# A change to a kernel

A Trainium2 kernel in raw Bass. Each change is traced through the code before it is run; then its result is given, and at the end why.

## The inputs

From the reference program:

~~~python
D_MODEL = 1024
BATCH = 1
SEQ = 1024
DEPTH = 1
CTX_LEN = 256
GRID_W = 64
D_MIX = D_MODEL
HEAD_DIM = 64
D_ATTN = D_MIX // 2
N_Q_HEADS = D_ATTN // HEAD_DIM
N_KV_HEADS = 2
Q_PER_KV = N_Q_HEADS // N_KV_HEADS
D_KV = N_KV_HEADS * HEAD_DIM
D_LRU = D_MIX - D_ATTN
LRU_BLOCKS = 8
LRU_BLOCK = D_LRU // LRU_BLOCKS
CONV_W = 4
CONV_PAD_LEFT = 2
RG_C = 8.0
ROPE_THETA = 10000.0
ROPE_FREQS = HEAD_DIM // 4
Q_BLOCK = 128
D_IN = D_ATTN + 2 * D_KV + 2 * D_LRU
PEER_HEADS = 8
PEER_NKEYS = 128
PEER_N = PEER_NKEYS * PEER_NKEYS
PEER_DKEY = 256
PEER_TOPK = 16
PEER_CHUNK = 128
N_MOD = 6
EPS = 1e-6
kernel_name = "hybrid_rglru_gqa_peer_prefix_dit"
_drawn_inputs = setup_inputs
def setup_inputs(seed: int = 0) -> dict:
    key = jax.random.key(seed)
    ks = jax.random.split(key, 26)
    f32 = jnp.float32
    def nrm(k, shape, scale):
        return jax.random.normal(k, shape, f32) * scale
    def gain(k, n):
        return 1.0 + 0.02 * jax.random.normal(k, (DEPTH, n), f32)
    a0 = jax.random.uniform(ks[25], (DEPTH, 2, D_LRU), f32, 0.9, 0.999)
    rg_lambda = jnp.log(a0) - jnp.log1p(-a0)
    return {
        "x": nrm(ks[0], (BATCH, SEQ, D_MODEL), 1.0),
        "c": nrm(ks[1], (BATCH, D_MODEL), 1.0),
        "ctx": nrm(ks[2], (BATCH, CTX_LEN, D_MODEL), 1.0),
        "c_ctx": nrm(ks[3], (D_MODEL,), 1.0),
        "w_mod": nrm(ks[4], (DEPTH, D_MODEL, N_MOD * D_MODEL), 0.5 * D_MODEL ** -0.5),
        "b_mod": nrm(ks[5], (DEPTH, N_MOD * D_MODEL), 0.01),
        "g_pre_mix": gain(ks[6], D_MODEL),
        "g_post_mix": gain(ks[7], D_MODEL),
        "g_pre_ffn": gain(ks[8], D_MODEL),
        "g_post_ffn": gain(ks[9], D_MODEL),
        "w_in": nrm(ks[10], (DEPTH, D_MODEL, D_IN), D_MODEL ** -0.5),
        "q_norm_g": gain(ks[11], HEAD_DIM),
        "k_norm_g": gain(ks[12], HEAD_DIM),
        "conv_w": nrm(ks[13], (DEPTH, CONV_W, D_LRU), CONV_W ** -0.5),
        "conv_b": nrm(ks[14], (DEPTH, D_LRU), 0.01),
        "rg_wa": nrm(ks[15], (DEPTH, 2, LRU_BLOCKS, LRU_BLOCK, LRU_BLOCK), LRU_BLOCK ** -0.5),
        "rg_ba": nrm(ks[16], (DEPTH, 2, D_LRU), 0.01),
        "rg_wi": nrm(ks[17], (DEPTH, 2, LRU_BLOCKS, LRU_BLOCK, LRU_BLOCK), LRU_BLOCK ** -0.5),
        "rg_bi": nrm(ks[18], (DEPTH, 2, D_LRU), 0.01),
        "rg_lambda": rg_lambda,
        "w_out": nrm(ks[19], (DEPTH, D_MIX, D_MODEL), D_MIX ** -0.5),
        "peer_wq": nrm(ks[20], (DEPTH, D_MODEL, PEER_HEADS * PEER_DKEY), D_MODEL ** -0.5),
        "peer_subkeys": nrm(ks[21], (DEPTH, PEER_HEADS, 2, PEER_NKEYS, PEER_DKEY // 2), (PEER_DKEY // 2) ** -0.5),
        "peer_u": nrm(ks[22], (DEPTH, PEER_N, D_MODEL), D_MODEL ** -0.5),
        "peer_v": nrm(ks[23], (DEPTH, PEER_N, D_MODEL), D_MODEL ** -0.5),
    }
def setup_inputs(seed=0):
    import zlib
    import numpy as np
    out = dict(_drawn_inputs(seed))
    spreads = {}
    factors = {'g_post_ffn': 8.0, 'q_norm_g': 8.0, 'k_norm_g': 8.0, 'rg_ba': 8.0, 'rg_bi': 6.926}
    for name, (base, spread) in spreads.items():
        noise = np.random.default_rng([zlib.crc32(name.encode()), seed]).standard_normal(out[name].shape)
        drawn = base * np.exp(spread * noise) if base else spread * noise
        out[name] = __import__('jax').numpy.asarray(drawn.astype(out[name].dtype))
    for name, factor in factors.items():
        out[name] = (out[name] * factor).astype(out[name].dtype)
    return out
~~~

## The kernel

This version passes the check below. Parts that the changes do not touch are left out, as marked.

~~~python
from contextlib import ExitStack
import numpy as np
import concourse.bass as bass
from concourse import mybir
ALU = mybir.AluOpType
ACT = mybir.ActivationFunctionType
AX = mybir.AxisListType.X
F32 = mybir.dt.float32
U32 = mybir.dt.uint32
P = 128
D = 1024
KT = D // P
SEQ, CTX = 1024, 256
GRID_W = 64
NX, NC_ = SEQ // P, CTX // P
NTOK = NX + NC_
HD = 64
NQ, NKV = 8, 2
D_ATTN = NQ * HD
D_KV = NKV * HD
D_LRU = 512
LF = D_LRU // P
D_IN = D_ATTN + 2 * D_KV + 2 * D_LRU
QKV = D_ATTN + 2 * D_KV
CONV_W, PADL = 4, 2
GAP = 3
# ... lines 27 to 30 left out
PH, NK, DK = 8, 128, 128
TOPK = 16
SLOTS = PH * TOPK
HALF_SLOTS = SLOTS // 2
# ... lines 35 to 37 left out
NEG = -3.0e38
# ... lines 39 to 44 left out
TOP_AT = (SLOTS + 4, SLOTS + 49)
TOP_EVERY = 8
LAST_SIM = 44
HEAD_START = (5, 7)
# ... lines 49 to 54 left out
class Chain:
    def __init__(self, eng, sem):
        self.eng, self.sem, self.base, self.k = eng, sem, 0, 0
    def step(self, ins):
        self.k += 1
        return ins.then_inc(self.sem, 1)
    def sync(self):
        self.eng.wait_ge(self.sem, self.base + self.k)
    def link(self, ins):
        self.step(ins)
        self.sync()
    def link_alone(self, ins, passed):
        self.link(ins)
        self.eng.sem_inc(passed, 1)
# ... lines 69 to 75 left out
def layer(nc, t):
    with ExitStack() as ctx:
# ... lines 78 to 81 left out
        ident = sb("ident", [P, P])
        wbig = sb("wbig", [P, KT * 2048])
        w_in = wbig[:, 0:KT * D_IN].rearrange("p (t n) -> p t n", t=KT)
# ... lines 85 to 88 left out
        rows = sb("rows", [P, D])
        G1, A2, B2, G2 = (32 * i for i in range(4))
        modc = sb("modc", [P, 4, KT])
        gcol = sb("gcol", [P, KT])
# ... lines 93 to 103 left out
        def view(n, *dims):
            assert at[0] + n <= ARENA, at[0] + n
            a = arena[:, at[0]:at[0] + n]
            at[0] += n
            if dims:
                names = "abcd"[:len(dims)]
                a = a.rearrange("p (%s) -> p %s" % (" ".join(names), " ".join(names)),
                                **dict(zip(names, dims)))
            return a
        XL = view(LF * XLW, LF, XLW)
        Z = view(LF * SEQ, LF, SEQ)
        lru_at = at[0]
        xp = view(2 * D, 2, D)
        hT = view(KT * 2 * P, KT, 2 * P)
        cosr = view(NTOK * HD, NTOK, HD)
        sinr = view(NTOK * HD, NTOK, HD)
        tabs = view(4 * NTOK * HD, 4, NTOK, HD)
        gq = view(2 * HD, 2, HD)
# ... lines 122 to 126 left out
        junk = view(D)
# ... lines 128 to 130 left out
        hf = view(LW)
        hb = view(LW)
        bd = view(16 * P, 16, P)
        ones = view(P)
        csil = view(2 * KT, 2, KT)
# ... lines 136 to 143 stand in the diff
        bmodl = wbig[:, 3 * 4096:3 * 4096 + 3 * 512].rearrange("p (i n) -> p i n", i=3)
        silb = wbig[:, 14336:14336 + KT * P].rearrange("p (t n) -> p t n", t=KT)
        at[0] = 0
        ring = view(RING * D, RING, D)
        wo = view(KT * D, KT, D)
        pr = view(KEYS)
        pT = view(KEYS, NTOK, P)
# ... lines 151 to 153 left out
        xm_new, xm_cur, hx_new, hx_cur = (view(D) for _ in range(4))
        mix = pr[:, 0:D]
        sq = pT.rearrange("p t n -> p (t n)")[:, 0:D]
        hxT = view(KT * P, KT, P)
        sc = view(8 * NK, 8, NK)
        diag = view(DIAGS * P, DIAGS, P)
        ff = hxT.rearrange("p t n -> p (t n)")
        act_, gx, wt, gate, top = (view(SLOTS) for _ in range(5))
        idxf = gx
# ... lines 163 to 169 stand in the diff
        q_tok = pr[:, 0:D]
        q_T = pT[:, 0:8, :]
        oneh = mix.rearrange("p (h k a) -> p h k a", h=4, k=TOPK)
        ixu = sb("ixu", [P, PH, 2, TOPK], U32)
        posu = sb("posu", [P, PH, TOPK], U32)
# ... lines 175 to 178 left out
        def bank(b, n=1):
            return psum[:, 512 * b:512 * (b + n)]
        q_scr = nc.dram_tensor("q_scr", (NX, P, 4 * P), F32, kind="Internal").ap()
        l_scr = nc.dram_tensor("l_scr", (LF, P, SEQ), F32, kind="Internal").ap()
        S = {n: sem(n) for n in (
# ... lines 184 to 190 stand in the diff
            "z_tanh", "z_in", "lam_abs", "lam_exp", "lruk_ready",
            "wq_loaded", "wo_loaded", "q_loaded", "l_loaded", "xc_loaded",
            "scores_ready", "negmax_ready", "probs_ready", "probs_normed", "pt_ready", "pt_out",
            "pv_ready", "att_ready", "out_half", "mix_sq", "mix_var", "mix_sd", "xm_ready", "xm_sq",
            "xm_var", "xm_sd", "hx_ready", "hxT_ready", "hxT_even", "hxT_odd", "q_ready", "q_out",
            "qT_ready", "qT_even", "qT_odd", "s_ready", "s_even", "s_odd", "gate_in", "gate_exp", "top_passed", "idx_ready",
            "xm_moved", "idx_taken", "u_opened", "v_opened", "u_used", "v_used", "vv_used", "gelu_in", "gelu_tanh", "w_ready", "diag_ready",
            "ffn_ready", "ffn_sq", "ffn_var", "ffn_sd", "ffn_read", "out_ready", "out_stored")}
        got = [sem(f"got{r}") for r in range(RING)]
        block = ctx.enter_context(nc.Block())
        @block.sync
# ... lines 202 to 222 stand in the diff
                sp.dma_start(rows[g:g + 1, :], t[name]).then_inc(S["gains_loaded"], 16)
            sp.dma_start(skT[:], t["subkeys"]).then_inc(S["sub_loaded"], 16)
            sp.wait_ge(S["bd_zeroed"], 2)
            for d in range(2):
# ... lines 227 to 231 left out
            with sp.Fori(1, NTOK // 2) as m:
                sp.wait_ge(S["xT_ready"], m)
                sp.dma_start(xp, t["xin"][bass.ds(m * 2, 2)].rearrange("t p d -> p t d"))\
                    .then_inc(S["x_loaded"], 16)
            sp.wait_ge(S["qkv_ready"], NTOK)
            sp.wait_ge(S["lru_ready"], LF * NTOK // 2)
            sp.wait_ge(S["z_ready"], LF * NX // 2)
            def late_block(n):
                if n >= 7:
                    sp.wait_ge(S["wm_used"], n - 2)
                sp.dma_start(wml[:, n % 3, :, :], wmv[:, :, 512 * n:512 * n + 512])\
                    .then_inc(S["wml_loaded%d" % (n % 3)], 16)
                sp.dma_start(bmodl[0:1, n % 3, :], t["b_mod"][:, 512 * n:512 * n + 512])\
                    .then_inc(S["wml_loaded%d" % (n % 3)], 16)
# ... lines 246 to 266 left out
            def store(c):
# ... lines 268 to 271 left out
                sp.sem_inc(S["ff_free"], 1)
            sp.sem_inc(S["ff_free"], 1)
# ... lines 274 to 277 left out
            sp.wait_ge(S["wm_used"], 12)
# ... lines 279 to 292 left out
        def _(pool):
# ... lines 294 to 297 left out
            nc.gpsimd.memset(ones, 1.0).then_inc(S["consts_made"], 1)
            nc.gpsimd.iota(iota16[:, :], pattern=[[1, TOPK]], base=0, channel_multiplier=0,
                           allow_small_or_imprecise_dtypes=True).then_inc(S["consts_made"], 1)
            pool.wait_ge(S["modc_ready"], 1)
            pool.wait_ge(S["wm_used"], 4)
            nc.gpsimd.memset(XL, 0.0).then_inc(S["bd_zeroed"], 1)
            nc.gpsimd.memset(bd, 0.0).then_inc(S["bd_zeroed"], 1)
            pool.sem_inc(S["q_free"], 1)
            with pool.Fori(0, NX) as x:
                pool.wait_ge(S["q_staged"], x + 1)
                pool.sem_inc(S["q_opened"], 1)
# ... lines 309 to 311 left out
                pool.sem_inc(S["q_free"], 1)
            pool.sem_inc(S["v_used"], len(V_PE))
            pool.sem_inc(S["vv_used"], len(V_VEC))
# ... lines 315 to 321 left out
            def gather(table, idx, j, r):
                pool.indirect_dma_start(ring[:, r, :], None, t[table],
                                        bass.IndirectOffsetOnAxis(idx[:, j:j + 1], 0)).then_inc(got[r], 16)
            with pool.Fori(0, NX) as c:
                ch.enter(c, 3)
                for j in range(SLOTS):
                    if j % HALF_SLOTS == 0:
                        i = j // HALF_SLOTS
                        pool.wait_ge(S["idx_ready"], 2 * c + i + 1)
                        pool.sem_inc(S["u_opened"], 1)
                        half = slice(j, j + HALF_SLOTS)
                        ch.link(nc.gpsimd.tensor_copy(idx_u[:, half], idx_new[:, half]))
                        pool.sem_inc(S["idx_taken"], 1)
# ... lines 335 to 338 left out
                    pool.sem_inc(S["u_opened"], 1)
                    gather("u", idx_u, j, j % RING)
                v_free(c, V_PE[-1])
                pool.sem_inc(S["v_opened"], 1)
                v_free(c, V_VEC[-1])
                pool.sem_inc(S["v_opened"], 1)
                ch.link(nc.gpsimd.tensor_copy(idx_v[:, :], idx_u[:, :]))
                for j in range(SLOTS):
# ... lines 347 to 350 left out
                    pool.sem_inc(S["v_opened"], 1)
                    gather("v", idx_v, j, j % RING)
            ch.leave(NX)
        def wait(eng, name, val):
            if isinstance(val, int) and val <= 0:
                return
            eng.wait_ge(S[name], val)
        @block.scalar
        def _(act):
# ... lines 360 to 363 left out
            def x_norm(m):
                act.wait_ge(S["x_loaded"], 16 * m + 16)
                ch.link(A(junk, xp[:, 0, :], ACT.Square, accum_out=small[:, 0:1]))
                A(junk, xp[:, 1, :], ACT.Square, accum_out=small[:, 1:2]).then_inc(S["x_sq"], 1)
                act.wait_ge(S["x_var"], m + 1)
                A(small[:, 2:4], small[:, 2:4], ACT.Sqrt).then_inc(S["x_sd"], 1)
            def x_mod(m, latent):
                sc_, sh_ = (0, 1) if latent else (2, 3)
                act.wait_ge(S["xT_ready"], m + 1)
# ... lines 373 to 375 left out
                ins.then_inc(S["hT_act"], 1)
            def pair(m, latent, more):
                lo = 0 if latent else D_ATTN
                for tt in range(2):
                    n = 2 * m + tt
                    act.wait_ge(S["qkv_ready"], n + 1)
                    wait(act, "rot_ready", n)
                    A(swp[:, lo:640], psum[:, 2048 + lo:2048 + 640], ACT.Square).then_inc(S["qk_sq"], 1)
                    act.wait_ge(S["qk_var"], n + 1)
                    A(small[:, 16 + lo // HD:26], small[:, 16 + lo // HD:26], ACT.Sqrt).then_inc(S["qk_sd"], 1)
                    if tt == 0 or latent:
                        for f in range(LF):
                            if tt == 0:
                                act.wait_ge(S["lru_ready"], LF * m + f + 1)
                                dst = XL[:, f, bass.ds(m * 256 + (PADL + GAP), 256)] if latent \
                                    else XL[:, f, PADL:PADL + CTX]
                            else:
                                act.wait_ge(S["z_ready"], LF * m - LF + f + 1)
                                dst = Z[:, f, bass.ds(m * 256 - 256, 256)]
                            A(dst, bank(6 + f % 2)[:, 0:256], ACT.Copy).then_inc(S["lz_out"], 1)
                    if latent:
                        act.wait_ge(S["qkT_ready"], n + 1)
                        act.wait_ge(S["q_free"], n - 1)
                        A(qst, bank(4), ACT.Copy).then_inc(S["q_staged"], 1)
                    if tt == 0 and more:
# ... lines 401 to 410 stand in the diff
                ch.enter(m - 1, 1)
                pair(m, True, True)
            ch.leave(NTOK // 2 - 2)
            pair(NTOK // 2 - 1, True, False)
# ... lines 415 to 417 left out
            def lru_gates(k):
                f, d = k // 2, k % 2
                act.wait_ge(S["gates_ready"], k + 1)
                wait(act, "lru_used", k - 1)
                kcol = lruk[:, LF * d + f:LF * d + f + 1]
                A(tr[:, d], psum[:, 0:LW], ACT.Tanh, scale=0.5, bias=lrub[:, d, 0, f:f + 1]).then_inc(S["gates_out"], 1)
                A(ti[:, d], psum[:, 1536:1536 + LW], ACT.Tanh, scale=0.5, bias=lrub[:, d, 1, f:f + 1])\
                    .then_inc(S["gates_out"], 1)
                act.wait_ge(S["gates_out"], 2 * k + 2)
                ch.link(A(av[:, d], tr[:, d], ACT.Exp, scale=kcol, bias=kcol))
                A(tr[:, d], tr[:, d], ACT.Tanh, scale=kcol, bias=kcol).then_inc(S["lru_a"], 1)
# ... lines 429 to 441 left out
            def probs(n, h):
                a, b = 44 + h % 2, 46 + h % 2
                act.wait_ge(S["negmax_ready"], n * NQ + h + 1)
                wait(act, "pt_ready", n * ATT_T + 3 * h)
# ... lines 446 to 459 left out
            def post(n, step, i):
                if (step, i) == ("out", 1):
                    act.wait_ge(S["out_half"], 2 * n + 2)
                    wait(act, "idx_ready", 2 * n)
                    A(sq, psum[:, 0:D], ACT.Square, accum_out=small[:, 48:49]).then_inc(S["mix_sq"], 1)
# ... lines 465 to 471 left out
                elif step == "hxT":
                    act.wait_ge(S["hxT_ready"], n + 1)
                    wait(act, "ff_free", n)
                    A(hxT[:, 4:8, :], bank(4), ACT.Copy).then_inc(S["hxT_odd"], 1)
                elif step == "q":
                    act.wait_ge(S["q_ready"], 4 * n + i + 1)
                    A(q_tok[:, 512 * (i % 2):512 * (i % 2) + 512], bank(i % 2), ACT.Copy).then_inc(S["q_out"], 1)
                elif step == "qT":
                    act.wait_ge(S["qT_ready"], 2 * n + i + 1)
                    A(q_T[:, 4:8, :], bank(4), ACT.Copy).then_inc(S["qT_odd"], 1)
                elif step == "s":
                    act.wait_ge(S["s_ready"], 2 * n + i + 1)
                    wait(act, "sc_used", 2 * n + i)
                    A(sc[:, 4:8, :], bank(5), ACT.Copy).then_inc(S["s_odd"], 1)
# ... lines 486 to 512 left out
            with act.Fori(0, NX - 1) as c:
# ... lines 514 to 516 left out
                for step in AFTER[:-1]:
                    post(c + 1, *step)
# ... lines 519 to 529 left out
        def _(dve):
            ch = Chain(dve, S["vec_chain"])
            V = nc.vector
            dve.sem_inc(S["ffn_read"], 1)
            dve.wait_ge(S["tanh_c"], 1)
            dve.wait_ge(S["consts_made"], 2)
            ch.link(V.scalar_tensor_tensor(csil, csil, 1.0, ccol, ALU.add, ALU.mult))
            ch.link(V.tensor_scalar(csil, csil, 0.5, None, ALU.mult))
            ch.link(V.tensor_copy(sil2, csil.rearrange("p i t -> p t i")))
# ... lines 539 to 580 stand in the diff
                ch.sync()
                dve.sem_inc(S["x_var"], 1)
                dve.wait_ge(S["x_sd"], m + 1)
                ch.link(V.reciprocal(small[:, 4:6], small[:, 2:4]))
                ch.step(V.tensor_scalar(xp[:, 0, :], xp[:, 0, :], small[:, 4:5], None, ALU.mult))
                V.tensor_scalar(xp[:, 1, :], xp[:, 1, :], small[:, 5:6], None, ALU.mult)\
                    .then_inc(S["xn_ready"], 1)
            def x_mod(m, latent):
                sc_, sh_ = (0, 1) if latent else (2, 3)
                dve.wait_ge(S["xT_first"], m + 1)
                for kt in range(KT):
                    ins = V.tensor_scalar(hT[:, kt, 0:P], psum[:, kt * P:(kt + 1) * P],
                                          modc[:, sc_, kt:kt + 1], modc[:, sh_, kt:kt + 1], ALU.mult, ALU.add)
                ins.then_inc(S["hT_vec"], 1)
            def pair(m, latent, more):
                h0 = 0 if latent else NQ
                lo = h0 * HD
                for tt in range(2):
                    n = 2 * m + tt
                    dve.wait_ge(S["qk_sq"], n + 1)
                    ch.step(V.tensor_copy(v[:, bass.ds(n, 1), :].rearrange("p o d -> p (o d)"),
                                          psum[:, 2048 + 640:2048 + 768]))
                    ch.link(V.tensor_reduce(small[:, 16 + h0:26],
                                            swp[:, lo:640].rearrange("p (h d) -> p h d", d=HD), AX, ALU.add))
                    ch.link(V.tensor_scalar(small[:, 16 + h0:26], small[:, 16 + h0:26], 1.0 / HD, EPS,
                                            ALU.mult, ALU.add))
                    dve.sem_inc(S["qk_var"], 1)
# ... lines 608 to 614 left out
                    wait(dve, "qkT_ready", n)
                    parts = [(1, NQ, 10)] + ([(0, 0, NQ)] if latent else [])
                    for i, a, b in parts:
                        k_ = b - a
                        tab = tabs[:, 2 * i + 1, bass.ds(n, 1), :].rearrange("p o d -> p (o d)")
                        for hf_ in range(2):
# ... lines 621 to 624 left out
                            ch.step(V.tensor_tensor(half_of(swp[:, a * HD:b * HD], hf_),
                                                    half_of(qk[:, a * HD:b * HD], 1 - hf_),
                                                    tb.unsqueeze(1).broadcast_to([P, k_, 2, 16]), ALU.mult))
                    ch.sync()
                    for i, a, b in parts:
                        k_ = b - a
                        q3 = qk[:, a * HD:b * HD].rearrange("p (h d) -> p h d", d=HD)
                        cs = tabs[:, 2 * i, bass.ds(n, 1), :].rearrange("p o d -> p (o d)")
                        ch.step(V.tensor_tensor(q3, q3, cs.unsqueeze(1).broadcast_to([P, k_, HD]), ALU.mult))
                    ch.sync()
                    if latent:
                        ch.step(V.tensor_tensor(rot[:, 0:D_ATTN], qk[:, 0:D_ATTN], swp[:, 0:D_ATTN], ALU.add))
                    for dup in range(2):
                        ch.step(V.tensor_tensor(
                            rot[:, 512:768].rearrange("p (k u d) -> p k u d", k=2, u=2)[:, :, dup, :],
                            qk[:, 512:640].rearrange("p (k d) -> p k d", k=2),
                            swp[:, 512:640].rearrange("p (k d) -> p k d", k=2), ALU.add))
                    ch.sync()
                    dve.sem_inc(S["rot_ready"], 1)
                    dve.wait_ge(S["qkT_ready"], n + 1)
                    V.tensor_copy(kT[:, :, bass.ds(n * P, P)],
                                  bank(5)[:, 0:2 * P].rearrange("p (k n) -> p k n", k=2)).then_inc(S["k_staged"], 1)
                    if tt == 0 and more:
                        x_norm(m + 1)
# ... lines 649 to 654 stand in the diff
                ch.enter(m - 1, PAIR_STEPS)
                pair(m, True, True)
            ch.leave(NTOK // 2 - 2)
            pair(NTOK // 2 - 1, True, False)
            dve.wait_ge(S["lruw_loaded"], 16 * 4)
# ... lines 660 to 662 left out
            ch.step(V.tensor_scalar(lb, lb, 0.5, None, ALU.mult))
            dve.wait_ge(S["lam_exp"], 1)
            ch.link(V.tensor_scalar(lt[:, 2, :], lt[:, 1, :], 2.0, None, ALU.add))
# ... lines 666 to 669 left out
            for k in range(15, 1, -2):
                ch.link(V.scalar_tensor_tensor(lt[:, 3, :], lt[:, 3, :], 1.0 / k, lt[:, 2, :], ALU.add, ALU.mult))
            ch.link(V.scalar_tensor_tensor(lt[:, 3, :], lt[:, 3, :], 1.0, lt[:, 1, :], ALU.add, ALU.mult))
            ch.link(V.tensor_scalar(lt[:, 4, :], lamf, -1.0, 0.0, ALU.mult, ALU.max))
            ch.link(V.scalar_tensor_tensor(lt[:, 4, :], lt[:, 3, :], 2.0, lt[:, 4, :], ALU.mult, ALU.add))
            ch.link(V.tensor_scalar(lruk[:, :], lt[:, 4, :], -RG_C / 2, None, ALU.mult))
            dve.sem_inc(S["lruk_ready"], 1)
            lx = slice(CTX + GAP, LW)
            dve.wait_ge(S["lz_out"], LF + 2 * LF * (NTOK // 2 - 1))
            def conv(f):
# ... lines 680 to 684 left out
                dve.sem_inc(S["conv_done"], 1)
            conv(0)
            dve.wait_ge(S["qkv_ready"], NTOK)
            dve.wait_ge(S["z_ready"], LF * NX // 2)
            V.tensor_copy(silb, csil[:, 0, :].unsqueeze(2).broadcast_to([P, KT, P])).then_inc(S["silb_ready"], 1)
            dve.wait_ge(S["q_stored"], 16 * NX)
            for f in range(LF):
# ... lines 692 to 700 left out
                for d in range(2):
# ... lines 702 to 704 left out
                    if d == 0:
                        ch.step(V.memset(a_[:, CTX:CTX + GAP], 1.0))
                        ch.link(V.memset(b_[:, CTX:CTX + GAP], 0.0))
                        wait(dve, "lru_stored", 16 * f)
                        ch.link(V.tensor_tensor_scan(hf, a_, b_, 0.0, ALU.mult, ALU.add))
                        dve.sem_inc(S["lru_used"], 1)
                    else:
                        ch.link(V.tensor_tensor_scan(hb[:, 0:CTX][:, ::-1], a_[:, 0:CTX][:, ::-1],
                                                     b_[:, 0:CTX][:, ::-1], 0.0, ALU.mult, ALU.add))
                        ch.link(V.tensor_tensor_scan(hb[:, lx][:, ::-1], a_[:, lx][:, ::-1], b_[:, lx][:, ::-1],
                                                     hb[:, 0:1], ALU.mult, ALU.add))
                zf, zt = Z[:, f, :], tr[:, 1, 0:SEQ]
                ch.link(V.tensor_tensor(zt, zf, zf, ALU.mult))
                ch.link(V.tensor_scalar(zt, zt, GELU_C, 1.0, ALU.mult, ALU.add))
                V.tensor_tensor(zt, zt, zf, ALU.mult).then_inc(S["z_in"], 1)
                ch.link(V.tensor_tensor(hf[:, lx], hf[:, lx], hb[:, lx], ALU.add))
                ch.link(V.scalar_tensor_tensor(hf[:, lx], hf[:, lx], 0.5, zf, ALU.mult, ALU.mult))
                if f == 0:
                    dve.wait_ge(S["gains_loaded"], 64)
                mod_row(4 + 2 * f)
                dve.wait_ge(S["z_tanh"], f + 1)
                ch.link(V.scalar_tensor_tensor(hf[:, lx], zt, 1.0, hf[:, lx], ALU.add, ALU.mult))
# ... lines 727 to 733 stand in the diff
                ch.link(V.tensor_reduce(small[:, a:a + 1], psum[:, 0:KEYS], AX, ALU.max))
                V.tensor_scalar(small[:, a:a + 1], small[:, a:a + 1], -HD ** -0.5, None, ALU.mult)\
                    .then_inc(S["negmax_ready"], 1)
            def att_step(n, h):
# ... lines 738 to 742 left out
                    negmax(n, h + 1)
            def root(count, at_, sq, var, sd):
                dve.wait_ge(S[sq], count)
                V.tensor_scalar(small[:, at_ + 1:at_ + 2], small[:, at_:at_ + 1], 1.0 / D, EPS,
# ... lines 747 to 759 stand in the diff
                    dve.sem_inc(S["top_passed"], 1)
# ... lines 761 to 777 stand in the diff
                ch.step(V.tensor_scalar(pabu[:, 0], posu[:, hs, :], 4, None, ALU.logical_shift_right))
                ch.link(V.tensor_scalar(pabu[:, 1], posu[:, hs, :], 15, None, ALU.bitwise_and))
                for p_ in range(2):
                    fill(TOP_AT[u] + TOP_EVERY * 4 + 3 * p_)
                    ch.link(V.tensor_tensor(
                        oneh.rearrange("p h k a -> p (h k) a"),
                        pabu[:, p_].rearrange("p h k -> p (h k)").unsqueeze(2).broadcast_to([P, 4 * TOPK, TOPK]),
                        iota16[:, :].unsqueeze(1).broadcast_to([P, 4 * TOPK, TOPK]), ALU.is_equal))
                    ch.link(V.tensor_tensor(oneh, oneh, ixu[:, hs, p_, :].unsqueeze(2)
                                            .broadcast_to([P, 4, TOPK, TOPK]), ALU.mult))
                    ch.link(V.tensor_reduce(selv[:, p_], oneh, AX, ALU.add))
                fill(TOP_AT[u] + TOP_EVERY * 4 + 6)
                wait(dve, "idx_taken", 2 * n - 1 + u)
                ch.link(V.scalar_tensor_tensor(idxf[:, 64 * u:64 * u + 64],
                                               selv[:, 0].rearrange("p h k -> p (h k)"), float(NK),
                                               selv[:, 1].rearrange("p h k -> p (h k)"), ALU.mult, ALU.add))
                ch.link(V.tensor_copy(idx_new[:, 64 * u:64 * u + 64], idxf[:, 64 * u:64 * u + 64]))
                dve.sem_inc(S["idx_ready"], 1)
            def post(n, fill):
                first = isinstance(n, int)
                fill(MIX_AT)
                root(n + 1, 48, "mix_sq", "mix_var", "mix_sd")
                dve.wait_ge(S["g1_ready"], n + 1)
                ch.link(V.scalar_tensor_tensor(mix, mix, small[:, 50:51], bank(2, 2), ALU.mult, ALU.mult))
                dve.wait_ge(S["xc_loaded"], 16 * n + 16)
                ch.link(V.tensor_tensor(xm_new, xm_new, mix, ALU.add))
                dve.sem_inc(S["xm_ready"], 1)
# ... lines 805 to 810 left out
                dve.sem_inc(S["hx_ready"], 1)
                fill(HXT_AT)
                dve.wait_ge(S["hxT_ready"], n + 1)
                wait(dve, "ff_free", n)
                V.tensor_copy(hxT[:, 0:4, :], bank(3)).then_inc(S["hxT_even"], 1)
                def open_half(u):
                    fill(QT_AT[u])
                    dve.wait_ge(S["qT_ready"], 2 * n + u + 1)
                    V.tensor_copy(q_T[:, 0:4, :], bank(3)).then_inc(S["qT_even"], 1)
                open_half(0)
                for u in range(2):
# ... lines 822 to 824 left out
                    dve.sem_inc(S["s_even"], 1)
# ... lines 826 to 828 left out
                    dve.sem_inc(S["top_passed"], 1)
# ... lines 830 to 840 left out
            def move():
                ch.step(V.tensor_copy(xm_cur, xm_new))
                ch.link(V.tensor_copy(hx_cur, hx_new))
                dve.sem_inc(S["xm_moved"], 1)
# ... lines 845 to 850 left out
            def weights(c):
# ... lines 852 to 859 left out
                dve.sem_inc(S["w_ready"], 1)
            def v_slots(c, lo, hi):
                for j in range(lo, hi):
# ... lines 863 to 870 left out
                    else:
                        ins = V.scalar_tensor_tensor(vacc, ring[:, r, :], wt[:, j:j + 1], vacc, ALU.mult, ALU.add)
                    ins.then_inc(S["vv_used"], 1)
            def finish(c, between):
# ... lines 875 to 877 left out
                dve.sem_inc(S["ffn_read"], 1)
                dve.sem_inc(S["ffn_ready"], 1)
# ... lines 880 to 884 left out
                dve.sem_inc(S["out_ready"], 1)
# ... lines 886 to 889 left out
            def begin(upto):
                hi = min(upto - TOP_AT[1], HEAD_START[1])
# ... lines 892 to 897 left out
            with dve.Fori(0, NX - 1) as c:
                ch.enter(c, CHUNK_STEPS)
                done = [HEAD_START[1]]
                def fill(upto):
                    lo, hi = done[0], min(upto, 2 * SLOTS)
                    if hi <= lo:
                        return
                    u_slots(c, lo, min(hi, SLOTS), hx_cur)
                    if lo < SLOTS <= hi:
                        weights(c)
                    v_slots(c, max(lo - SLOTS, 0), hi - SLOTS)
                    done[0] = hi
                negmax(c + 1, 0)
                for h in range(NQ):
                    fill(HEADS_AT + PER_HEAD * h)
                    att_step(c + 1, h)
                post(c + 1, fill)
                fill(2 * SLOTS)
# ... lines 916 to 922 left out
            v_slots(NX - 1, 0, SLOTS)
            finish(NX - 1, lambda: None)
        @block.tensor
        def _(pe):
# ... lines 927 to 956 stand in the diff
                    for kt in range(KT):
                        ins = T(psum[:, tt * D + kt * P:tt * D + (kt + 1) * P], xp[:, tt, kt * P:(kt + 1) * P],
                                ident[:, :])
                    ins.then_inc(S["xT_ready" if tt else "xT_first"], 1)
            def pair(m, latent, more):
                pe.wait_ge(S["hT_vec"], m + 1)
                out_before = LF + 2 * LF * (m - 1)
                for tt in range(2):
                    n = 2 * m + tt
                    toks = slice(tt * P, tt * P + P)
                    wait(pe, "k_staged", n)
                    if latent:
                        if tt:
                            pe.wait_ge(S["q_staged"], n - 2)
                        for kt in range(KT):
                            M(bank(4), lhsT=hT[:, kt, toks], rhs=w_in[:, kt, 0:512], start=(kt == 0), stop=(kt == KT - 1))
                    for kt in range(KT):
                        ins = M(bank(5)[:, 0:256], lhsT=hT[:, kt, toks], rhs=w_in[:, kt, 512:768],
                                start=(kt == 0), stop=(kt == KT - 1))
                    ins.then_inc(S["qkv_ready"], 1)
                    if tt == 0:
                        pe.wait_ge(S["hT_act"], m + 1)
                    if tt == 0 or latent:
                        for f in range(LF):
# ... lines 981 to 983 left out
                            else:
                                wait(pe, "lz_out", l - 1)
                            o = QKV + D_LRU * tt + f * P
                            for kt in range(KT):
                                ins = M(bank(6 + f % 2)[:, 0:256], lhsT=w_in[:, kt, o:o + P], rhs=hT[:, kt, :],
                                        start=(kt == 0), stop=(kt == KT - 1))
                            ins.then_inc(S["z_ready" if tt else "lru_ready"], 1)
                    pe.wait_ge(S["rot_ready"], n + 1)
                    if latent:
                        for j in range(4):
                            T(bank(4)[:, j * P:(j + 1) * P], rot[:, j * P:(j + 1) * P], ident[:, :])
                    for j in range(2):
                        ins = T(bank(5)[:, j * P:(j + 1) * P], rot[:, 512 + j * P:512 + (j + 1) * P], ident[:, :])
                    ins.then_inc(S["qkT_ready"], 1)
                if more:
# ... lines 999 to 1006 stand in the diff
            pe.wait_ge(S["bd_loaded"], 16 * 8)
            pe.wait_ge(S["lz_out"], LF + 2 * LF * (NTOK // 2 - 1))
            for f in range(LF):
                pe.wait_ge(S["conv_done"], f + 1)
                for d in range(2):
                    wait(pe, "gates_out", 4 * f + 2 * d)
                    for g in range(2):
                        for o in range(0, LW, 512):
                            w = min(512, LW - o)
                            ins = M(psum[:, 1536 * g + o:1536 * g + o + w], lhsT=bd[:, (2 * d + g) * LF + f, :],
# ... lines 1017 to 1019 left out
                mod_block(4 + 2 * f)
                mod_block(5 + 2 * f)
            def scores(n, h):
                if h == 0:
                    pe.wait_ge(S["q_loaded"], 16 * n + 16)
                    wait(pe, "s_even", 2 * n)
                    wait(pe, "s_odd", 2 * n)
                wait(pe, "probs_ready", n * NQ + h)
# ... lines 1028 to 1033 left out
            def att_step(n, h):
# ... lines 1035 to 1037 left out
                for g in range(3):
                    l = 3 * h + g
                    wait(pe, "pt_out", n * ATT_T + l - 1)
                    for j in range(4 if g < 2 else 2):
                        kt = 4 * g + j
                        ins = T(bank(3 + l % 2)[:, j * P:(j + 1) * P], pr[:, kt * P:(kt + 1) * P], ident[:, :])
                    ins.then_inc(S["pt_ready"], 1)
                wait(pe, "att_ready", n * NQ + h - 1)
# ... lines 1046 to 1132 left out
            spread(3, G2, "g2_ready")
            v_slots(NX - 1, SLOTS - RING, SLOTS)
def _rope_tables():
    f = np.float32
    nf = HD // 4
# ... lines 1138 to 1141 left out
    cos = np.stack([cos, cos], 2).reshape(SEQ, HD)
    sin = np.stack([-sin, sin], 2).reshape(SEQ, HD)
    cos = np.concatenate([np.ones((CTX, HD), f), cos])
    sin = np.concatenate([np.zeros((CTX, HD), f), sin])
    return [np.ascontiguousarray(a.reshape(NTOK, P, HD).transpose(1, 0, 2).astype(f)) for a in (cos, sin)]
def kernel(**inputs):
    import concourse.bacc as bacc
    from concourse.bass_utils import run_bass_kernel_spmd as run
    one = {n: np.ascontiguousarray(np.asarray(a)) for n, a in inputs.items()}
    cos, sin = _rope_tables()
    def cols(a):
        return np.moveaxis(a.reshape(a.shape[:-1] + (-1, P)), -1, 0)
# ... lines 1154 to 1159 stand in the diff
        "conv_w": cols(one["conv_w"][0]).transpose(0, 2, 1), "conv_b": cols(one["conv_b"][0]),
        "lru_bias": np.stack([cols(one["rg_ba"][0]), cols(one["rg_bi"][0])], 2),
        "rg_lambda": cols(one["rg_lambda"][0]), "rg_wa": one["rg_wa"][0], "rg_wi": one["rg_wi"][0], "w_out": one["w_out"][0], "wq": one["peer_wq"][0],
        "subkeys": one["peer_subkeys"].reshape(2 * PH, NK, DK).transpose(2, 0, 1), "u": one["peer_u"][0], "v": one["peer_v"][0],
        "cos": cos, "sin": sin,
# ... lines 1165 to 1168 left out
    t["out"] = nc.dram_tensor("out", (NX, P, D), F32, kind="ExternalOutput").ap()
# ... lines 1170 to 1172 left out
    return r.results[0]["out"].reshape(1, SEQ, D)
~~~

## The check

Each version is built for the chip and then run in the instruction-level simulator with its race detector on. The run must end, and the outputs must be finite and agree with the reference within bounds. A version can fail by a data race, a semaphore race, a deadlock, NaN or inf, wrong values, a read of memory that it has not written, or a refusal by the build. The simulator fills memory that was never written with NaN and refuses most reads of bytes that still belong to an earlier tile. The race detector takes semaphore waits and drains, with what follows from them, as order. Queue order serves between TensorE's matmuls and transposes, except in the row-tile case below; on another engine it does not order a compute instruction's write after an earlier compute instruction's read, whatever the distance. It also counts as data races, when nothing orders them, two engines on one PSUM bank and 32-partition quadrant, reads included; two matmuls from different row tiles of one tiling mode into one bank and quadrant; and two Pool instructions in which different Q7 cores both read or both write the same 16 partitions, the cores being counted from each operand's start partition. A wait on an engine's compute instruction covers its earlier compute instructions. Most reads of SBUF or PSUM bytes last written under another tensor's name are refused, padding included.

## Change 1, to the kernel above

~~~diff
--- before.py
+++ after.py
@@ -136,8 +136,7 @@
         at[0] = 0
         wm = view(2 * 4096, 2, KT, 512)
         at[0] = early_at
-        bmod = view(2 * D)
-        rowm = view(2 * D)
+        bcol = view(2 * KT)
         ccol = view(2 * KT, 2, KT)
         sil2 = view(2 * KT, KT, 2)
         wml = wbig[:, 0:3 * 4096].rearrange("p (i t n) -> p i t n", i=3, t=KT)
@@ -163,7 +162,6 @@
         vacc = hx_cur
         cand = view(TOPK * TOPK)
         cnd2 = view(TOPK * TOPK)
-        tk = cnd2[:, 0:NK]
         tv = view(2 * TOPK, 2, TOPK)
         pabu = cand[:, 0:P].bitcast(U32).rearrange("p (a h k) -> p a h k", a=2, h=4)
         selv = cand[:, P:2 * P].rearrange("p (a h k) -> p a h k", a=2, h=4)
@@ -184,7 +182,7 @@
             "consts_made", "vec_chain", "act_chain", "pool_chain",
             "c_loaded", "bmod_loaded", "gains_loaded", "wm_loaded0", "wm_loaded1", "wml_loaded0", "wml_loaded1", "wml_loaded2", "wm_used", "sub_loaded",
             "silu_ready", "silb_ready", "tanh_c", "g1_ready", "a2_ready", "b2_ready", "g2_ready", "mod_out", "modT_ready", "modc_ready",
-            "w_in_loaded", "x_loaded", "x_sq", "x_var", "x_sd", "xn_ready", "xT_first", "xT_ready", "hT_vec", "hT_act",
+            "w_in_loaded", "w_in_rest", "x_loaded", "x_sq", "x_var", "x_sd", "xn_ready", "xT_first", "xT_ready", "hT_vec", "hT_act",
             "qkv_ready", "lru_ready", "z_ready", "lz_out", "qk_sq", "qk_var", "qk_sd", "qkv_read", "rot_ready", "qkT_ready",
             "q_staged", "q_free", "q_opened", "ff_free", "sc_used", "k_staged", "q_stored", "tab_loaded", "lruw_loaded", "bd_zeroed", "bd_loaded",
             "conv_done", "gates_ready", "gates_out", "lru_a", "lru_m", "lru_s", "lru_used", "lru_out", "lru_stored",
@@ -202,21 +200,25 @@
         def _(sp):
             for i, name in enumerate(("c", "c_ctx")):
                 sp.dma_start(ccol[:, i, :], t[name].rearrange("(p t) -> p t", p=P)).then_inc(S["c_loaded"], 16)
-            sp.dma_start(bmod[0:1, :], t["b_mod"][:, 0:2 * D]).then_inc(S["bmod_loaded"], 16)
+            sp.dma_start(bcol, t["b_col"]).then_inc(S["bmod_loaded"], 16)
             wmv = t["w_mod"].rearrange("(p t) n -> p t n", p=P)
             for n in range(4):
                 if n >= 2:
                     sp.wait_ge(S["wm_used"], n - 1)
                 sp.dma_start(wm[:, n % 2, :, :], wmv[:, :, 512 * n:512 * n + 512])\
                     .then_inc(S["wm_loaded%d" % (n % 2)], 16)
+                if n == 0:
+                    sp.dma_start(xp, t["xin"][0:2].rearrange("t p d -> p t d")).then_inc(S["x_loaded"], 16)
                 if n == 1:
                     sp.dma_start(gcol[:, :], t["g_pre_mix"]).then_inc(S["gains_loaded"], 16)
-                    sp.dma_start(xp, t["xin"][0:2].rearrange("t p d -> p t d")).then_inc(S["x_loaded"], 16)
                     sp.dma_start(cosr, t["cos"]).then_inc(S["tab_loaded"], 16)
                     sp.dma_start(sinr, t["sin"]).then_inc(S["tab_loaded"], 16)
                     for i, name in enumerate(("q_norm_g", "k_norm_g")):
                         sp.dma_start(gq[:, i, :], t[name].broadcast_to([P, HD])).then_inc(S["tab_loaded"], 16)
-            sp.dma_start(w_in, t["w_in"].rearrange("(t p) n -> p t n", p=P)).then_inc(S["w_in_loaded"], 16)
+            w_inv = t["w_in"].rearrange("(t p) n -> p t n", p=P)
+            for lo, hi in ((D_ATTN, QKV + D_LRU), (0, D_ATTN), (QKV + D_LRU, D_IN)):
+                sp.dma_start(w_in[:, :, lo:hi], w_inv[:, :, lo:hi])\
+                    .then_inc(S["w_in_loaded" if lo == D_ATTN else "w_in_rest"], 16)
             for dst, name in ((lrub, "lru_bias"), (lam, "rg_lambda"), (convw, "conv_w"), (convb, "conv_b")):
                 sp.dma_start(dst[:], t[name]).then_inc(S["lruw_loaded"], 16)
             for g, name in ((G1, "g_post_mix"), (A2, "g_pre_ffn"), (G2, "g_post_ffn")):
@@ -401,10 +403,10 @@
                         x_norm(m + 1)
                 if more:
                     x_mod(m + 1, True)
+            x_norm(0)
             act.wait_ge(S["modc_ready"], 1)
             act.wait_ge(S["wm_used"], 4)
             act.wait_ge(S["bd_zeroed"], 2)
-            x_norm(0)
             x_mod(0, False)
             pair(0, False, True)
             with act.Fori(1, NTOK // 2 - 1) as m:
@@ -539,42 +541,16 @@
             dve.sem_inc(S["silu_ready"], 1)
             def mod_row(n):
                 dve.wait_ge(S["wm_used"], n + 1)
-                src, at_ = bank(n % 2 if n < 4 else 6 + n % 2), slice(512 * (n % 2), 512 * (n % 2) + 512)
-                if n < 4:
-                    ins = V.tensor_copy(rowm[0:2, 512 * n:512 * n + 512], src[0:2, :])
+                src, at_ = bank(6 + n % 2), slice(512 * (n % 2), 512 * (n % 2) + 512)
+                r = (G1, B2, A2, G2)[n // 2 - 2]
+                src, dst = src[r:r + 1, :], rows[r:r + 1, at_]
+                if r == B2:
+                    ins = V.tensor_copy(dst, src)
+                elif r == A2:
+                    ins = V.scalar_tensor_tensor(dst, src, 1.0, dst, ALU.add, ALU.mult)
                 else:
-                    r = (G1, B2, A2, G2)[n // 2 - 2]
-                    src, dst = src[r:r + 1, :], rows[r:r + 1, at_]
-                    if r == B2:
-                        ins = V.tensor_copy(dst, src)
-                    elif r == A2:
-                        ins = V.scalar_tensor_tensor(dst, src, 1.0, dst, ALU.add, ALU.mult)
-                    else:
-                        ins = V.tensor_tensor(dst, src, dst, ALU.mult)
+                    ins = V.tensor_tensor(dst, src, dst, ALU.mult)
                 ins.then_inc(S["mod_out"], 1)
-            for n in range(4):
-                mod_row(n)
-            dve.wait_ge(S["modT_ready"], 1)
-            dve.wait_ge(S["gains_loaded"], 16)
-            cols = bank(2)[:, 0:4 * KT].rearrange("p (j i) -> p i j", i=2)
-            for i in range(2):
-                ch.step(V.scalar_tensor_tensor(modc[:, 2 * i, :], cols[:, i, KT:2 * KT], 1.0, gcol[:, :],
-                                               ALU.add, ALU.mult))
-                ch.link(V.tensor_copy(modc[:, 2 * i + 1, :], cols[:, i, 0:KT]))
-            dve.sem_inc(S["modc_ready"], 1)
-            dve.wait_ge(S["tab_loaded"], 64)
-            half = "p n (x h f) -> p n x h f"
-            for i in range(2):
-                g = gq[:, i, :]
-                ch.step(V.tensor_tensor(tabs[:, 2 * i], cosr, g.unsqueeze(1).broadcast_to([P, NTOK, HD]), ALU.mult))
-                g4 = g.rearrange("p (x h f) -> p x h f", x=2, h=2)
-                for hf_ in range(2):
-                    for x_ in range(2):
-                        o = 32 * x_ + 16 * hf_
-                        ch.step(V.tensor_tensor(tabs[:, 2 * i + 1, :, o:o + 16], sinr[:, :, o:o + 16],
-                                                g4[:, x_, 1 - hf_, :].unsqueeze(1).broadcast_to([P, NTOK, 16]),
-                                                ALU.mult))
-            ch.sync()
             def x_norm(m):
                 dve.wait_ge(S["x_sq"], m + 1)
                 ch.step(V.tensor_scalar(small[:, 2:4], small[:, 0:2], 1.0 / D, EPS, ALU.mult, ALU.add))
@@ -649,6 +625,29 @@
                 if more:
                     x_mod(m + 1, True)
             x_norm(0)
+            dve.wait_ge(S["tab_loaded"], 64)
+            half = "p n (x h f) -> p n x h f"
+            for i in range(2):
+                g = gq[:, i, :]
+                ch.step(V.tensor_tensor(tabs[:, 2 * i], cosr, g.unsqueeze(1).broadcast_to([P, NTOK, HD]), ALU.mult))
+                g4 = g.rearrange("p (x h f) -> p x h f", x=2, h=2)
+                for hf_ in range(2):
+                    for x_ in range(2):
+                        o = 32 * x_ + 16 * hf_
+                        ch.step(V.tensor_tensor(tabs[:, 2 * i + 1, :, o:o + 16], sinr[:, :, o:o + 16],
+                                                g4[:, x_, 1 - hf_, :].unsqueeze(1).broadcast_to([P, NTOK, 16]),
+                                                ALU.mult))
+            ch.sync()
+            dve.wait_ge(S["wm_used"], 4)
+            dve.wait_ge(S["bmod_loaded"], 16)
+            dve.wait_ge(S["gains_loaded"], 16)
+            cols = bank(4)[:, 0:4 * KT].rearrange("p (j i) -> p i j", i=2)
+            for i in range(2):
+                ch.step(V.tensor_tensor(modc[:, 2 * i + 1, :], cols[:, i, 0:KT], bcol[:, 0:KT], ALU.add))
+                ch.link(V.tensor_tensor(modc[:, 2 * i, :], cols[:, i, KT:2 * KT], bcol[:, KT:2 * KT], ALU.add))
+                ch.link(V.scalar_tensor_tensor(modc[:, 2 * i, :], modc[:, 2 * i, :], 1.0, gcol[:, :],
+                                               ALU.add, ALU.mult))
+            dve.sem_inc(S["modc_ready"], 1)
             x_mod(0, False)
             pair(0, False, True)
             with dve.Fori(1, NTOK // 2 - 1) as m:
@@ -727,7 +726,7 @@
                 dve.sem_inc(S["lru_out"], 1)
                 dve.sem_inc(S["lru_used"], 1)
                 mod_row(5 + 2 * f)
-            dve.wait_ge(S["mod_out"], 12)
+            dve.wait_ge(S["mod_out"], 8)
             def negmax(n, h):
                 a = 44 + h % 2
                 dve.wait_ge(S["scores_ready"], n * NQ + h + 1)
@@ -747,13 +746,19 @@
                                 ALU.mult, ALU.add).then_inc(S[var], 1)
                 dve.wait_ge(S[sd], count)
                 ch.link(V.reciprocal(small[:, at_ + 2:at_ + 3], small[:, at_ + 1:at_ + 2]))
-            def top16(vals, idx, src, scratch):
+            def top16(lists):
                 passed = S["top_passed"]
-                ch.link_alone(V.max(vals[:, 0:8], src), passed)
-                ch.step(V.max_index(idx[:, 0:8], vals[:, 0:8], src))
-                ch.link_alone(V.match_replace(scratch, vals[:, 0:8], src, NEG), passed)
-                ch.link_alone(V.max(vals[:, 8:16], scratch), passed)
-                ch.link_alone(V.max_index(idx[:, 8:16], vals[:, 8:16], scratch), passed)
+                def each(op, alone=True):
+                    for vals, idx, src, scratch in lists:
+                        ch.step(op(vals, idx, src, scratch))
+                    if alone:
+                        ch.sync()
+                        dve.sem_inc(passed, 1)
+                each(lambda vals, idx, src, scratch: V.max(vals[:, 0:8], src))
+                each(lambda vals, idx, src, scratch: V.max_index(idx[:, 0:8], vals[:, 0:8], src), alone=False)
+                each(lambda vals, idx, src, scratch: V.match_replace(scratch, vals[:, 0:8], src, NEG))
+                each(lambda vals, idx, src, scratch: V.max(vals[:, 8:16], scratch))
+                each(lambda vals, idx, src, scratch: V.max_index(idx[:, 8:16], vals[:, 8:16], scratch))
             def retrieve(n, u, fill, meanwhile):
                 for j in range(4):
                     fill(TOP_AT[u] + TOP_EVERY * j)
@@ -761,17 +766,14 @@
                     h = 4 * u + j
                     if j == 3:
                         meanwhile()
-                    for p_ in range(2):
-                        if p_:
-                            fill(TOP_AT[u] + TOP_EVERY * j + 3)
-                            dve.sem_inc(S["top_passed"], 1)
-                        top16(tv[:, p_, :], ixu[:, h, p_, :], sc[:, 2 * j + p_, :], tk)
-                    fill(TOP_AT[u] + TOP_EVERY * j + 5)
+                    top16([(tv[:, p_, :], ixu[:, h, p_, :], sc[:, 2 * j + p_, :], cnd2[:, p_ * NK:(p_ + 1) * NK])
+                           for p_ in range(2)])
+                    fill(TOP_AT[u] + TOP_EVERY * j + 4)
                     ch.link(V.tensor_tensor(cand.rearrange("p (a b) -> p a b", a=TOPK),
                                             tv[:, 0, :].unsqueeze(2).broadcast_to([P, TOPK, TOPK]),
                                             tv[:, 1, :].unsqueeze(1).broadcast_to([P, TOPK, TOPK]), ALU.add))
                     dve.sem_inc(S["top_passed"], 1)
-                    top16(top[:, TOPK * h:TOPK * h + TOPK], posu[:, h, :], cand, cnd2)
+                    top16([(top[:, TOPK * h:TOPK * h + TOPK], posu[:, h, :], cand, cnd2)])
                 dve.sem_inc(S["sc_used"], 1)
                 fill(TOP_AT[u] + TOP_EVERY * 4)
                 hs = slice(4 * u, 4 * u + 4)
@@ -927,30 +929,22 @@
             M = nc.tensor.matmul
             T = nc.tensor.transpose
             pe.wait_ge(S["consts_made"], 2)
+            def mod_columns(n):
+                pe.wait_ge(S["wm_loaded%d" % (n % 2)], 16 * (n // 2 + 1))
+                for j in range(4):
+                    o = 2 * (4 * n + j)
+                    for kt in range(KT):
+                        ins = M(bank(4)[:, o:o + 2], lhsT=wm[:, n % 2, kt, j * P:(j + 1) * P], rhs=sil2[:, kt, :],
+                                start=(kt == 0), stop=(kt == KT - 1))
+                ins.then_inc(S["wm_used"], 1)
             def mod_block(n):
-                w = 2 if n < 4 else P
-                wait(pe, "mod_out", n - 1)
-                if n < 4:
-                    pe.wait_ge(S["wm_loaded%d" % (n % 2)], 16 * (n // 2 + 1))
-                    out, bias, wts = bank(n % 2)[0:w, :], bmod[0:1, 512 * n:512 * n + 512], wm[:, n % 2]
-                else:
-                    pe.wait_ge(S["wml_loaded%d" % (n % 3)], 32 * (n // 3 if n % 3 else n // 3 - 1))
-                    out, bias, wts = bank(6 + n % 2), bmodl[0:1, n % 3, :], wml[:, n % 3]
-                M(out, lhsT=ones[0:1, 0:w], rhs=bias, start=True, stop=False)
+                wait(pe, "mod_out", n - 5)
+                pe.wait_ge(S["wml_loaded%d" % (n % 3)], 32 * (n // 3 if n % 3 else n // 3 - 1))
+                out = bank(6 + n % 2)
+                M(out, lhsT=ones[0:1, :], rhs=bmodl[0:1, n % 3, :], start=True, stop=False)
                 for kt in range(KT):
-                    lhs = sil2[:, kt, :] if n < 4 else silb[:, kt, :]
-                    ins = M(out, lhsT=lhs, rhs=wts[:, kt, :], start=False, stop=(kt == KT - 1))
+                    ins = M(out, lhsT=silb[:, kt, :], rhs=wml[:, n % 3, kt, :], start=False, stop=(kt == KT - 1))
                 ins.then_inc(S["wm_used"], 1)
-            pe.wait_ge(S["silu_ready"], 1)
-            pe.wait_ge(S["bmod_loaded"], 16)
-            for n in range(4):
-                mod_block(n)
-            pe.wait_ge(S["mod_out"], 4)
-            for j in range(2 * KT):
-                ins = T(bank(2)[:, 2 * j:2 * j + 2], rowm[0:2, j * P:(j + 1) * P], ident[0:2, 0:2])
-            ins.then_inc(S["modT_ready"], 1)
-            pe.wait_ge(S["mod_out"], 4)
-            pe.wait_ge(S["w_in_loaded"], 16)
             def x_transpose(m):
                 pe.wait_ge(S["xn_ready"], m + 1)
                 for tt in range(2):
@@ -999,8 +993,15 @@
                     x_transpose(m + 1)
                     if latent:
                         pe.wait_ge(S["q_staged"], 2 * m)
+            pe.wait_ge(S["silu_ready"], 1)
+            mod_columns(0)
+            mod_columns(1)
             x_transpose(0)
+            mod_columns(2)
+            mod_columns(3)
+            pe.wait_ge(S["w_in_loaded"], 16)
             pair(0, False, True)
+            pe.wait_ge(S["w_in_rest"], 32)
             with pe.Fori(1, NTOK // 2 - 1) as m:
                 pair(m, True, True)
             pair(NTOK // 2 - 1, True, False)
@@ -1154,6 +1155,7 @@
     arrays = {
         "xin": np.concatenate([one["ctx"][0], one["x"][0]]).reshape(NTOK, P, D),
         "c": one["c"].reshape(D), "c_ctx": one["c_ctx"], "w_mod": one["w_mod"][0], "b_mod": one["b_mod"],
+        "b_col": cols(one["b_mod"][0, 0:2 * D]),
         "g_pre_mix": cols(one["g_pre_mix"][0]), "g_post_mix": one["g_post_mix"], "g_pre_ffn": one["g_pre_ffn"],
         "g_post_ffn": one["g_post_ffn"], "w_in": one["w_in"][0], "q_norm_g": one["q_norm_g"],
         "k_norm_g": one["k_norm_g"],
~~~

### Trace

1. The diff, hunk by hunk.
 - `bmod` and `rowm` (2048 words each) give way to `bcol` (16 words); `ccol` and `sil2` move down in the arena from `early_at`.
 - `tk` goes.
 - Semaphore `w_in_rest` is added.
 - SP: `bcol` is loaded from `b_col`; `xp` is loaded at n = 0; `w_in` comes in three column pieces.
 - ACT: `x_norm(0)` moves above three waits.
 - DVE: `mod_row` loses n < 4; the `modc` and `tabs` code moves after `x_norm(0)`; `modc` is read from bank 4.
 - DVE: the final `mod_out` wait goes from 12 to 8.
 - `top16` takes a list of lists; `retrieve` runs both p_ together with scratch halves of `cnd2`, and its fills change.
 - PE: `mod_columns` on bank 4; `mod_block` only for n >= 4, with wait `n - 5`; a new start order; `w_in_rest` is waited for at 32.
 - Host: `b_col`.

2. Values of the columns. Block n, j writes `bank(4)[:, o:o + 2]` with o = 2(4n + j): n=0, j=0 gives columns 0:2; n=1, j=3 gives 14:16; n=3, j=3 gives 30:32. The output partition is feature (4n+j)·128+p, and the columns are c and c_ctx. `"p (j i) -> p i j"` over 32 columns gives j = 0..15, with 0:8 the shift and 8:16 the scale. `cols(b_mod[0, 0:2 * D])` reshapes to (16,128) and moves 128 first, so `bcol[p, j]` is the bias of feature 128j+p. `modc[2i]` becomes (scale + bias + 1)·gain, as the old row with its bias did. The values match.

3. Accumulation in bank 4. Do sixteen `start` matmuls in one bank spoil each other? Each group of 8 kt finishes before the next starts. The Trainium skill's PSUM page says that `first_mm` clears bits over the bank and not data, and that only an open group loses its sum. No two groups are open together. Each result stays, and all 32 columns on 128 partitions are written before DVE reads.

4. Bank conflicts at the start. `x_transpose(0)` writes words 0..2047, banks 0 to 3, between the column blocks; bank 4 is apart. DVE reads bank 4 after `wait_ge(S["wm_used"], 4)`, the last column matmul. PE then does `pair(0, False, True)`, which writes banks 5, 6 and 7 and begins with `pe.wait_ge(S["hT_vec"], 1)`; DVE increments that after `modc`. Bank 4 is next written in pair(1), later still. ACT's Square in pair 0 reads from 2048+512, bank 5. No conflict.

5. Deadlock at the start. SP issues wm 0 and xp, then wm 1 and the tables; n=2 waits `wm_used` 1 and n=3 waits 2. PE needs `silu_ready` and runs columns 0 and 1, giving `wm_used` 2. `x_transpose(0)` needs `xn_ready` 1. That comes from DVE `x_norm(0)`, which needs `x_sq` and `x_sd` from ACT, whose `x_norm(0)` now needs `x_loaded` 16 and `x_var`. Then columns 2 and 3 need `wm_loaded0` 32 and `wm_loaded1` 32, both issued by then. DVE passes `tab_loaded` 64 (four DMAs), `wm_used` 4, `bmod_loaded` 16, and gives `modc_ready`. Pool memsets, `bd_zeroed` 2 lets SP and ACT go on. Had ACT kept its old order, `xn_ready` would wait for `modc_ready` in a circle; the moved `x_norm(0)` breaks that. No cycle.

6. Does ACT's early `x_norm(0)` write over live bytes? It writes `junk` and `small`; DVE writes `xp`. `xp` lies from `lru_at`, past XL and Z. Z is 4096 words and XL must hold 4 rows of over 1279, so `wm` (8192 words) ends below. `early_at` is set in a line left out. The old `bmod`..`sil2` span of 4128 words could not cover `cosr`, `sinr` or `gq`, which DMAs fill with no wait on it, nor could it fit inside `hT` (2048) or `tabs` (2560). So the early write of `tabs` is clear of `bcol`. Whether the span begins on `junk` is not printed. `hf`, `hb` and `bd` sum to 1283+1283+2048 = 4614 words just before `ones`, room enough, and Pool's `modc_ready` wait before the memset of `bd` would suit that place, but this is not proven.

7. Pool's memset of XL covers part of `wm`, and that of `bd` may cover early buffers. Pool waits `modc_ready` 1 and `wm_used` 4: `bcol` was read before the first, `wm` and `sil2` before the second. Closed by those two waits.

8. `w_in` pieces. The first covers columns 512..1279 on `w_in_loaded`. Pair 0 reads 512:768 and, for tt = 0 only, 768+128f up to 1280. Pair 1 needs 0:512 and 1280:1792, both counted into `w_in_rest`; the wait is for 32, the full sum of the two DMAs, so no partial count can meet it. `late_block` overwrites `wbig` only after `z_ready`, hence after PE's wait. Closed.

9. `gains_loaded` at 16. Could the later row DMAs fill the count before `gcol` has landed? The engine page warns of that for two DMAs sharing a semaphore. The order of issue (`gcol` at n=1, the rows after n=3's wait on `wm_used` 2) and the threshold are untouched, and the kernel passed its check with the same increments against the same wait. The DVE wait still stands behind `wm_used` 4. The change adds no new increment here.

10. `mod_out` counts. Now n = 4..11 give 8 increments. `mod_block(6)` waits 1, which is `mod_row(4)`, the last reader of bank 6; `mod_block(11)` waits 6, `mod_row(9)`, bank 7. For n = 4 and 5 the helper skips values <= 0; banks 6 and 7 are free by PE's full `lz_out` wait. DVE ends at 8, reachable. `wm_used` still reaches 4 + 8 = 12 for SP. A hidden wait on `mod_out` in left-out lines cannot be excluded, but DVE's own final wait hands the rows on to later signals.

11. `top16` dependencies. Two `max` write `tv[:, 0, 0:8]` and `tv[:, 1, 0:8]`, then sync. `max_index` and `match_replace` read those; scratch is `cnd2[:, 0:128]` and `cnd2[:, 128:256]`, disjoint. Sync, then `max` into 8:16 from scratch, sync, `max_index`, sync. `match_replace` writes scratch whose earlier readers were synced at the end of the last `top16`. The next head's write of `tv` follows the `cand` add, which is linked. The unsynced pair `max_index`, `match_replace` only read in common. Each wait is still followed by a `sem_inc` before the next operation.

12. Chain count. The loop uses `CHUNK_STEPS` per trip. Old head: 5 + 5 + 1 + 5 = 16 steps. New: 10 + 1 + 5 = 16. `sem_inc` is no step. Equal, so bases hold. `top_passed` falls from 15 to 10 per head, counting the one that opens it; no printed line waits on it.

13. Fills. The +3 and +5 marks become +4, below the next +8. `fill` runs from `done[0]` upward and the trip still ends with `fill(2 * SLOTS)`; `begin` still caps at `HEAD_START[1]` = 7. For u = 1 its marks give 0, 4, 7 where they gave 0, 3, 5, 7. The total is unchanged.

14. Operand rules. The new DVE adds take one PSUM and one SBUF input, both at partition 0. Arena use in the early layout, from `early_at` on, shrinks. One semaphore is added.

15. Weighing. No printed line leads to a failure. The riskiest new access is DVE's read of bank 4 beside PE's new start order, closed by `dve.wait_ge(S["wm_used"], 4)` and PE's `hT_vec` wait. What remains open is the unseen place of `early_at` against `junk`, a possible race and not a shown one. The forecast is a pass.

Verdict before the run: it passes the check (chance of passing: 79 in 100).

### Result

The version passed the check.

## Why change 1 passed

A near version failed with a semaphore race:

~~~text
SemaphoreRace: PE (I-9067) waits for semaphore $124 w_in_loaded >= 16, which can be met by SP (I-67) (incremented it to 16) and also by SP (I-69) (incremented it to 48): on hardware the wait may pass after either.
~~~

From that version to this one:

~~~diff
--- before.py
+++ after.py
@@ -183,5 +183,5 @@
             "c_loaded", "bmod_loaded", "gains_loaded", "wm_loaded0", "wm_loaded1", "wml_loaded0", "wml_loaded1", "wml_loaded2", "wm_used", "sub_loaded",
             "silu_ready", "silb_ready", "tanh_c", "g1_ready", "a2_ready", "b2_ready", "g2_ready", "mod_out", "modT_ready", "modc_ready",
-            "w_in_loaded", "x_loaded", "x_sq", "x_var", "x_sd", "xn_ready", "xT_first", "xT_ready", "hT_vec", "hT_act",
+            "w_in_loaded", "w_in_rest", "x_loaded", "x_sq", "x_var", "x_sd", "xn_ready", "xT_first", "xT_ready", "hT_vec", "hT_act",
             "qkv_ready", "lru_ready", "z_ready", "lz_out", "qk_sq", "qk_var", "qk_sd", "qkv_read", "rot_ready", "qkT_ready",
             "q_staged", "q_free", "q_opened", "ff_free", "sc_used", "k_staged", "q_stored", "tab_loaded", "lruw_loaded", "bd_zeroed", "bd_loaded",
@@ -218,5 +218,6 @@
             w_inv = t["w_in"].rearrange("(t p) n -> p t n", p=P)
             for lo, hi in ((D_ATTN, QKV + D_LRU), (0, D_ATTN), (QKV + D_LRU, D_IN)):
-                sp.dma_start(w_in[:, :, lo:hi], w_inv[:, :, lo:hi]).then_inc(S["w_in_loaded"], 16)
+                sp.dma_start(w_in[:, :, lo:hi], w_inv[:, :, lo:hi])\
+                    .then_inc(S["w_in_loaded" if lo == D_ATTN else "w_in_rest"], 16)
             for dst, name in ((lrub, "lru_bias"), (lam, "rg_lambda"), (convw, "conv_w"), (convb, "conv_b")):
                 sp.dma_start(dst[:], t[name]).then_inc(S["lruw_loaded"], 16)
@@ -1001,5 +1002,5 @@
             pe.wait_ge(S["w_in_loaded"], 16)
             pair(0, False, True)
-            pe.wait_ge(S["w_in_loaded"], 48)
+            pe.wait_ge(S["w_in_rest"], 32)
             with pe.Fori(1, NTOK // 2 - 1) as m:
                 pair(m, True, True)
~~~

The place most easily broken is the split load of `w_in`. PE starts `pair(0, False, True)` after only the piece with columns 512..1279, while two more DMAs are in flight.

In the near version all three pieces increment `w_in_loaded`. PE waits for 16, but the three increments total 48, and nothing orders the later ones after that wait or after the first piece's increment. The message names exactly this: `w_in_loaded >= 16` can be met by I-67 (to 16) and also by I-69 (to 48).

This version sends the piece with `lo == D_ATTN` to `w_in_loaded`, so a single DMA increments it and 16 is its full count. The pieces `(0, D_ATTN)` and `(QKV + D_LRU, D_IN)` go to `w_in_rest`, and `pe.wait_ge(S["w_in_rest"], 32)` is their full sum, so neither wait is for a partial count. Pair 0 reads only columns 512..1279, and pair 1 comes after the second wait.

The rule is in the message and also on the Trainium skill's DMA page: with two DMAs in flight on one semaphore, the later one's early engine completions can fill the count. The pass itself is a simulator result; a chip was not run.

The trace in hindsight. The forecast was right. Step 8 decided it: the first piece alone on `w_in_loaded`, 32 as "the full sum of the two DMAs". It did not spell out that `w_in_loaded` now has one incrementer, and step 15 ranked the bank 4 read as riskier. Step 4's list of banks for `pair(0, False, True)` is incomplete: its closing `x_transpose(m + 1)` also writes banks 0 to 3, which leaves the finding on bank 4 as it was.

Step 9 closed `gains_loaded` at 16 on the earlier pass, not on a line that orders the row DMAs' increments after DVE's wait or after `gcol`'s increment. The printed SP lines show none. The result settles it for this checker only; why it is accepted there is not shown, and a chip was not run.

Step 6 left `early_at` against `junk` unproven, and step 10 a hidden `mod_out` wait; the pass settles both for the simulator.

To carry over. When one DMA is split so that a consumer can start on its first piece, check whether each semaphore wait asks for the full sum of the DMAs that may already be in flight on it; a piece awaited alone is safe on a semaphore of its own, or where the other pieces' increments are ordered after that wait or after its own increment.
